# A change to a kernel

A Trainium2 kernel in raw Bass. Each change is traced through the code before it is run; then its result is given, and at the end why.

## The inputs

From the reference program:

~~~python
D_MODEL = 1024
BATCH = 1
SEQ = 256
DEPTH = 2
D_A = 512
CONV_WIDTH = 3
H_B = 4
DK_B = 128
DV_B = 128
D_BK = H_B * DK_B
D_BV = H_B * DV_B
HGRN_CHUNK = 16
G_C = 4
GC_CH = 128
D_C = G_C * GC_CH
SGU_CHUNK = 128
D_FF = 2816
N_EXPERTS = 8
TOP_K = 2
D_FF_EXPERT = 2816
N_DENSE = (DEPTH + 1) // 2
N_MOE = DEPTH // 2
N_IN = 3 * D_A + 2 * D_BK + 2 * D_BV + 2 * D_C + 3 * D_MODEL
EPS = 1e-6
LB_FLOOR = 1e-30
kernel_name = "hybrid_conv_hgrn2_gmlp_moe_adaln"
_drawn_inputs = setup_inputs
def setup_inputs(seed: int = 0) -> dict:
    key = jax.random.key(seed)
    ks = jax.random.split(key, 32)
    f32 = jnp.float32
    def nrm(k, shape, scale):
        return jax.random.normal(k, shape, f32) * scale
    return {
        "x": nrm(ks[0], (BATCH, SEQ, D_MODEL), 1.0),
        "c": nrm(ks[1], (BATCH, D_MODEL), 1.0),
        "ada_w": nrm(ks[2], (DEPTH, D_MODEL, 6 * D_MODEL), D_MODEL ** -0.5),
        "ada_b": nrm(ks[3], (DEPTH, 6 * D_MODEL), 0.02),
        "norm_mix_w": 1.0 + nrm(ks[4], (DEPTH, D_MODEL), 0.02),
        "norm_ffn_w": 1.0 + nrm(ks[5], (DEPTH, D_MODEL), 0.02),
        "w_in": nrm(ks[6], (DEPTH, D_MODEL, N_IN), D_MODEL ** -0.5),
        "conv_w": nrm(ks[7], (DEPTH, CONV_WIDTH, D_A), CONV_WIDTH ** -0.5),
        "hgrn_lb_logits": nrm(ks[8], (DEPTH, D_BK), 0.5),
        "hgrn_norm_w": 1.0 + nrm(ks[9], (DEPTH, D_BV), 0.02),
        "sgu_norm_w": 1.0 + nrm(ks[10], (DEPTH, D_C), 0.02),
        "sgu_w": nrm(ks[11], (DEPTH, G_C, SGU_CHUNK, SGU_CHUNK), SGU_CHUNK ** -0.5),
        "sgu_b": 1.0 + nrm(ks[12], (DEPTH, G_C, SGU_CHUNK), 0.1),
        "w_br_a": nrm(ks[13], (DEPTH, D_A, D_MODEL), D_A ** -0.5),
        "w_br_b": nrm(ks[14], (DEPTH, D_BV, D_MODEL), D_BV ** -0.5),
        "w_br_c": nrm(ks[15], (DEPTH, D_C, D_MODEL), D_C ** -0.5),
        "w_o": nrm(ks[16], (DEPTH, D_MODEL, D_MODEL), D_MODEL ** -0.5),
        "ffn_w1": nrm(ks[17], (N_DENSE, D_MODEL, D_FF), D_MODEL ** -0.5),
        "ffn_w3": nrm(ks[18], (N_DENSE, D_MODEL, D_FF), D_MODEL ** -0.5),
        "ffn_w2": nrm(ks[19], (N_DENSE, D_FF, D_MODEL), D_FF ** -0.5),
        "moe_router_w": nrm(ks[20], (N_MOE, D_MODEL, N_EXPERTS), D_MODEL ** -0.5),
        "moe_router_b": nrm(ks[21], (N_MOE, N_EXPERTS), 0.01),
        "moe_w1": nrm(ks[22], (N_MOE, N_EXPERTS, D_MODEL, D_FF_EXPERT), D_MODEL ** -0.5),
        "moe_w3": nrm(ks[23], (N_MOE, N_EXPERTS, D_MODEL, D_FF_EXPERT), D_MODEL ** -0.5),
        "moe_w2": nrm(ks[24], (N_MOE, N_EXPERTS, D_FF_EXPERT, D_MODEL), D_FF_EXPERT ** -0.5),
        "final_norm_w": 1.0 + nrm(ks[25], (D_MODEL,), 0.02),
    }
def setup_inputs(seed=0):
    import zlib
    import numpy as np
    out = dict(_drawn_inputs(seed))
    spreads = {}
    factors = {'hgrn_lb_logits': 3.821,
     'hgrn_norm_w': 14.009,
     'sgu_norm_w': 17.71,
     'moe_router_b': 33.455,
     'final_norm_w': 7.944,
     'norm_ffn_w': 3.29}
    for name, (base, spread) in spreads.items():
        noise = np.random.default_rng([zlib.crc32(name.encode()), seed]).standard_normal(out[name].shape)
        drawn = base * np.exp(spread * noise) if base else spread * noise
        out[name] = __import__('jax').numpy.asarray(drawn.astype(out[name].dtype))
    for name, factor in factors.items():
        out[name] = (out[name] * factor).astype(out[name].dtype)
    return out
~~~

## The kernel

This version passes the check below. Parts that the changes do not touch are left out, as marked.

~~~python
from contextlib import ExitStack
import concourse.bass as bass
from concourse import mybir
P = 128
F32 = mybir.dt.float32
F32R = mybir.dt.float32r
I32 = mybir.dt.int32
U32 = mybir.dt.uint32
U8 = mybir.dt.uint8
ALU = mybir.AluOpType
ACT = mybir.ActivationFunctionType
AX_X = mybir.AxisListType.X
T = 256
TT = T // P
D = 1024
KD = D // P
HB = 4
FF = 2816
NF = FF // P
# ... lines 20 to 32 left out
COLS = {n: 512 * c for c, n in enumerate(["ab", "ac", "ah", "q", "f", "i", "g", "u", "v"])}
# ... lines 34 to 36 left out
BRANCHES = ["a", "c", "b"]
WO_ORDER = [(0, 0), (1, 0), (0, 1), (1, 1), (2, 0), (2, 1), (3, 0), (3, 1)]
ADA_B, LB_ROW, NA_ROWS = 0, 96, 104
NMIX, NFFN, CONV, HNW, SNW, NB_ROWS = 0, 16, 32, 56, 64, 72
PIECE = 1024
GROUPS = [list(range(4 * g, min(4 * g + 4, NF))) for g in range(-(-NF // 4))]
WIDE_ROWS = [0, 1]
TAIL, MIXED = 4, 5
HID = 2 * KD * len(WIDE_ROWS) + KD + KD // 2
NPC = HID + NF
MIXED0 = HID - KD // 2
RAW = 11
SPL = 6
AHEAD = SPL - 1
assert NPC % RAW == 0 and NPC % SPL == 0 and NPC % 3 == 0
NADA = 6 * DEPTH
START = [(s, h, p) for h in range(2) for s in (1, 0) for p in range(4)]
DIRECT = [(1, 0, 2), (0, 0, 2)]
# ... lines 55 to 71 stand in the diff
TURNED = [20, 20, 36, 36, HID]
ROUTE_AT = [12, 18, 24, 32]
# ... lines 74 to 80 stand in the diff
    plan = [("c", "D")] + [(("x", j), "A") for j in range(4)] + [(("vec", 0), "A")]
    for l in range(DEPTH):
        for g in HEAD_GROUPS:
            plan += [((l, g, j), "A" if g in ("f", "ab", "ac", "i", "u") else "D") for j in range(2)]
            if l == 0 and g == "q":
                plan += [(("wt", 0), "D"), (("wt", 1), "D")]
        for b in BRANCHES:
            for hh in range(2):
                plan += [((l, "gate" + b, 2 * hh + tt), "A") for tt in range(TT)]
                plan += [((l, "y" + b, 2 * hh + tt), "D") for tt in range(TT)]
        plan += [((l, "wo", j), "D") for j in range(4)]
        if l == 0:
            plan += [(("ffn", j), "D") for j in range(NF)] + [(("mod", s), "D") for s in NORM_SUMS]
    plan += [(("xtok", j), "A") for j in range(3)] + [("logits", "D")]
    plan += [(("htok", j), "A") for j in range(4)] + [(("xtok", 3), "A"), ("rank", "D")]
    plan += [(("g2", j), "A") for j in range(2)]
    return plan
def event_plan():
    plan = []
    for l in range(DEPTH):
        if l == 0:
            plan += [((0, "norm1"), "A"), (("half", 0), "D"), (("half", 1), "D")]
        else:
# ... lines 104 to 113 stand in the diff
UNITS = unit_plan()
EVENTS = event_plan()
UNIT_AT = {k: n for n, (k, _) in enumerate(UNITS)}
EVENT_AT = {k: n for n, (k, _) in enumerate(EVENTS)}
def unit_signals():
    used = direct = 0
    signal = {}
    for key, _ in UNITS:
        kind = key[1] if len(key) == 3 and isinstance(key, tuple) else key[0]
        if kind in START_GROUPS and key[0] == 0:
            used += 1
            signal[key] = ("used", used, used)
        elif kind in ("i", "v", "ffn", "gatea", "gateb", "gatec", "ya", "yb", "yc"):
            used += (2 if kind[0] == "y" else 4) if key[-1] % 2 == 0 else 0
            signal[key] = ("used", used, used)
# ... lines 129 to 131 left out
        else:
            direct += 1
            used += NF if key == ("mod", NORM_SUMS[0]) else 0
# ... lines 135 to 138 left out
def dense_pieces():
    sections = iter(ADA_ORDER)
    out = []
    def section():
        s = next(sections)
        return [(("ada", k), "ada_w", s // 6, k * P, (s % 6) * D, PIECE) for k in range(KD)]
    section(), section()
    for h in range(2):
        for piece in START:
            s, half, p = piece
            if half == h:
                kind = ("mod", DIRECT.index(piece)) if piece in DIRECT else ("start", PRODUCTS.index(piece))
# ... lines 151 to 153 left out
    for l in range(DEPTH):
        for g in HEAD_GROUPS:
            if l == 0 and g in START_GROUPS:
                pass
            elif g in ("i", "v"):
                out += [("split", "w_in", l, q * 256, COLS[g], 512) for q in range(4)]
            else:
                out += [("split", "w_in", l, q * 512, COLS[g] + 256 * j, 256) for j in range(2) for q in range(2)]
            if g == "f":
                two = section()
            if g == "f" and l:
                out += two[:4]
            if g == "ab" and l == 0:
                out[-2:] = two[:2] + out[-2:] + two[2:4]
# ... lines 168 to 174 stand in the diff
                out += [("split", "w_br_" + b, l, q * 256, 512 * hh, 512) for q in range(2)]
        out += [("split", "w_o", l, q * 512, 256 * j, 256) for j, q in WO_ORDER]
        if l == 0:
            ada = sum((section() for _ in FFN_ADA), [])
            for pair in range(NF // 2):
                out += [("split", w, 0, q * 512, 256 * pair, 256) for w in ("ffn_w1", "ffn_w3") for q in range(2)]
                out += ada[:FFN_TAKE[pair]]
                ada = ada[FFN_TAKE[pair]:]
            assert not ada
            ada = sum((section() for _ in DOWN_ADA), [])
            for f in range(NF):
                out += [("split", "ffn_w2", 0, f * P, 0, PIECE)] + ada[:DOWN_TAKE[f]]
                ada = ada[DOWN_TAKE[f]:]
    assert next(sections, None) is None
# ... lines 189 to 191 left out
SPLIT_POS = [pos for pos, p in enumerate(PIECES) if p[0] == "split"]
ADA_POS = [pos for pos, p in enumerate(PIECES) if p[0][0] in ("ada", "start")]
MOD_POS = [pos for pos, p in enumerate(PIECES) if p[0][0] == "mod"]
# ... lines 195 to 198 left out
ADA_DONE = {s: START_ADA + KD * n for n, s in enumerate(s for s in ADA_ORDER if s != 1)}
FFN_END = SIGNAL["ffn", NF - 1][2]
FILL_FROM = FFN_END - 10
ZERO_AT = {SPLIT_POS[FILL_FROM + 2 * n]: b for n, b in enumerate(ZERO_BLOCKS)}
assert len(SPLIT_POS) == NSPLIT and len(ADA_POS) == NADA * KD - len(DIRECT)
def emptied(plan, upto, who):
    return sum(1 for _, w in plan[:upto + 1] if w == who)
def program(nc, x, c, ada_w, ada_b, norm_mix_w, norm_ffn_w, w_in, conv_w, lb_logits, hgrn_norm_w,
# ... lines 207 to 209 left out
    with ExitStack() as ctx:
        def sb(name, shape, dt=F32):
            return ctx.enter_context(nc.sbuf_tensor(name, shape, dt))
        def sem(name):
            return ctx.enter_context(nc.semaphore(name))
# ... lines 215 to 221 left out
        with ExitStack() as dense:
            hS = dense.enter_context(nc.sbuf_tensor("hS", [P, 2, KD, T], F32R))
            merged = dense.enter_context(nc.sbuf_tensor("merged", [P, KD, T], F32))
        hidE = sb("hidE", [P, 2, NF, CAP], F32R)
        sb("spare", [P, 3 * KD * T - 2 * NF * CAP])
        xE = yS[:, :, :, :].rearrange("p a b t -> p a (b t)").rearrange("p a (k s) -> p a k s", k=KD)
        adacc = sb("adacc", [P, D])
        xT = sb("xT", [P, KD, T])
        sig = sb("sig", [P, 4, 512])
        with ExitStack() as ffn:
            hid_hi = ffn.enter_context(nc.sbuf_tensor("hid_hi", [P, NF + 2, T], F32R))
# ... lines 233 to 272 left out
        FB, KB, QB, GB, QT, KT, ITOK, AB, AC, AH = (work[:, j, :] for j in range(10))
        VTOK, UB, GS, YB, OSQ, OSD = AB, AC, KB, FB, KT, QT
        hid_lo = [hid_16[:, f, :] for f in range(16)] \
            + [yS[:, f // HB, f % HB, :] for f in range(NF - 16)]
        h_back = xE
        xrow = sig[:, :, :].rearrange("p a b -> p (a b)").rearrange("p (t d) -> p t d", t=TT)
        stackA = merged[:, 0, 0:P]
        stackB = merged[:, 1, 0:P]
        stackC = merged[:, 2, 0:P]
        wrow = AC.rearrange("p (l g s) -> p l g s", l=DEPTH, g=HB)
        def whole(n):
            return work[:, (0, 1, 2, 6)[n], :]
        htok = work[:, 0:2, :]
        oacc = work[:, 4:6, :]
        ye = work[:, 6, :]
        scf = sc[:, :, :, :].rearrange("p a b c -> p (a b c)")
        gwT = scf[:, 0:T]
# ... lines 290 to 296 stand in the diff
        fwbc = adacc[:, :]
        xrow1 = work[:, 9, :]
        yg = work[:, 0:4, :]
        xrows = nc.dram_tensor("token_rows", (XROWS, D), F32, kind="Internal").ap()
        yrows = nc.dram_tensor("expert_rows", (YROWS, D), F32, kind="Internal").ap()
        s_small = sem("small_loaded")
        s_x = sem("x_loaded")
        s_more = sem("later_small_loaded")
        s_fw = sem("finalw_loaded")
        s_out = sem("out_stored")
        s_fhi = sem("ffn_tile_high")
        s_flo = sem("ffn_tile_low")
        s_sqsum = sem("squares_summed")
        s_dn = sem("down_first_bank_of_pair_ready")
        s_dx = sem("down_first_bank_of_pair_added")
# ... lines 312 to 325 left out
        s_ev = sem("event_ready")
        s_eA = sem("act_event_emptied")
        s_eD = sem("dve_event_emptied")
# ... lines 329 to 368 left out
        s_lo = sem("dve_low_parts")
        s_used = sem("pieces_used")
        s_silu = sem("hidden_silu_rows")
        s_hrow = sem("hidden_rows_ready")
        s_turn = sem("hidden_rows_turned")
        s_hhi = sem("hidden_high_ready")
        s_hlo = sem("hidden_low_ready")
        s_gath = sem("next_tokens_turned")
        s_tok = sem("first_tokens_gathered")
        s_xhi = sem("tokens_high_ready")
        s_xlo = sem("tokens_low_ready")
        s_sct = sem("scatter_results")
        s_add = sem("scatter_added")
        s_gate = sem("last_gates_turned")
# ... lines 383 to 389 stand in the diff
            (stackA[LB_ROW:LB_ROW + 8, :], lb_logits.rearrange("l (r p) -> (l r) p", p=P)),
            (stackB[NMIX:NMIX + 16, :], norm_mix_w.rearrange("l (r p) -> (l r) p", p=P)),
            (stackB[NFFN:NFFN + 16, :], norm_ffn_w.rearrange("l (r p) -> (l r) p", p=P)),
            (stackB[CONV:CONV + 24, :], conv_w.rearrange("l w (r p) -> (l w r) p", p=P)),
            (stackB[HNW:HNW + 8, :], hgrn_norm_w.rearrange("l (r p) -> (l r) p", p=P)),
            (stackB[SNW:SNW + 8, :], sgu_norm_w.rearrange("l (r p) -> (l r) p", p=P)),
        ]
        more_small = [
            (wrow.rearrange("p l g s -> p (l g) s"), sgu_w.rearrange("l g t s -> t (l g) s")),
            (sgub[:, :, :, :].rearrange("p l g t -> p (l g t)"),
             sgu_b.rearrange("(a l) g t -> a (l g t)", a=1).to_broadcast([P, DEPTH * HB * P])),
            (rtw[:, :, :], router_w[0].rearrange("(k p) e -> p k e", p=P)),
            (rtb[:, :], router_b.to_broadcast([P, NE])),
        ]
        @block.sync
        def _(sp):
# ... lines 406 to 409 left out
            ordinal = {pos: n for n, pos in enumerate(SPLIT_POS)}
            ada_n = {pos: n for n, pos in enumerate(ADA_POS)}
            def released(pos):
# ... lines 413 to 415 left out
                elif use[0] in ("ada", "start"):
# ... lines 417 to 419 left out
            for pos, (_, name, l, row, col, cols) in enumerate(PIECES):
# ... lines 421 to 440 left out
            def item_sources(e):
# ... lines 442 to 450 left out
                return src + [(1, w2[f * P:(f + 1) * P, :].rearrange("(k p) n -> p k n", p=P)) for f in range(NF)]
# ... lines 452 to 462 left out
            def first_pieces(i, e):
                for n, (k, src) in enumerate(item_sources(e)[:RAW]):
# ... lines 465 to 467 left out
            def other_pieces(i, e):
                for n, (k, src) in list(enumerate(item_sources(e)))[RAW:]:
# ... lines 470 to 472 left out
            for n, (k, src) in enumerate(item_sources(0)[:RAW]):
# ... lines 474 to 486 left out
            done = 0
            for tt in range(TT):
                for o in FINAL[tt]:
                    done += 1
                    sp.wait_ge(s_fin, done)
                    sp.dma_start(out[0, tt * P:(tt + 1) * P, o], oacc[:, tt, o]).then_inc(s_out, 16)
            sp.wait_ge(s_out, 16 * done)
        @block.gpsimd
        def _(pool):
# ... lines 496 to 524 left out
            pool.wait_ge(s_ev, EVENT_AT[("ada", 9)] + 1)
            pool.dma_start(fwbc, final_norm_w.rearrange("(a d) -> a d", a=1).to_broadcast([P, D])).then_inc(s_fw, 16)
            pool.wait_ge(s_idx, 1)
            pool.wait_ge(s_uA, emptied(UNITS, UNIT_AT[("htok", 3)], "A"))
# ... lines 529 to 552 left out
        def _(pe):
            units, events, pieces = [0], [0], [0]
            def open_unit(key):
                n = units[0]
                assert UNITS[n][0] == key, (key, UNITS[n])
                if n >= 4:
                    who = UNITS[n - 4][1]
                    pe.wait_ge(s_uA if who == "A" else s_uD, emptied(UNITS, n - 4, who))
                units[0] += 1
                return psU[n % 4]
            def open_event(key):
                n = events[0]
                assert EVENTS[n][0] == key, (key, EVENTS[n])
                if n >= 2:
                    who = EVENTS[n - 2][1]
                    pe.wait_ge(s_eA if who == "A" else s_eD, emptied(EVENTS, n - 2, who))
                events[0] += 1
                return psA[2 * (n % 2)], psA[2 * (n % 2) + 1]
# ... lines 571 to 626 left out
            def turn_merged(l, i, bank):
# ... lines 628 to 630 left out
                for m in range(2):
                    col = (2 * i + m) % 4 * P
                    for tt in range(TT):
                        row = merged[:, 4 * (i // 2) + 2 * tt:4 * (i // 2) + 2 * tt + 2, :].rearrange("p a b -> p (a b)")
# ... lines 635 to 647 left out
            def ada_sum(s, bank=None, ks=range(KD)):
                pe.wait_ge(s_afree, ADA_DONE[s])
                if bank is None:
                    bank = open_unit(("mod", s)) if s in NORM_SUMS else open_event(("ada", s))[0]
                acc = accumulator(s)
                for k in ks:
                    last = mm(bank[:, k:k + 1], acc[:, k * P:(k + 1) * P], ones[:, 0:1], True, True)
                if ks[-1] == KD - 1:
                    last.then_inc(s_unit if s in NORM_SUMS else s_ev, 1)
# ... lines 657 to 670 left out
            def half_section(s, h):
                acc = ada1 if s else adacc
                bank = psA[2 * (EVENT_AT["half", h] % 2) + 1 - s]
                first = (s, h) not in [piece[:2] for piece in DIRECT]
                pe.wait_ge(s_afree, max(i for i, piece in enumerate(PRODUCTS) if piece[:2] == (s, h)) + 1)
# ... lines 676 to 688 left out
            def start_units():
                keys = [(0, g, j) for g in START_GROUPS for j in range(2)]
                banks = []
                for n, key in enumerate(keys):
# ... lines 693 to 696 left out
                    for m in range(2):
                        for k in range(4):
                            if n == 0 and m == 0 and k % 2 == 0:
                                pe.wait_ge(s_hf, k // 2 + 1)
                            mm(banks[n][:, m * T:(m + 1) * T], whole(n)[:, k * 256 + m * P:k * 256 + (m + 1) * P],
                               merged[:, k, :], m == 0 and k == 0, False)
                    if n == 2:
                        open_event(("half", 1))
# ... lines 705 to 708 left out
                for n, key in enumerate(keys):
# ... lines 710 to 716 left out
            def level(l, j):
# ... lines 718 to 721 left out
                banks = open_event((l, "lev", j))
                for h in range(HB):
                    o = slice(h * P, (h + 1) * P)
                    if j == 0:
                        mm(banks[0][:, o], KB[:, h * T:h * T + P], QB[:, h * T:h * T + P], True, True)
                        last = mm(banks[1][:, o], KT[:, HB * P + h * P:HB * P + (h + 1) * P], QB[:, h * T + P:(h + 1) * T], True, True)
                    elif j < NLEV - 1:
                        last = mm(banks[0][:, o], KT[:, o], QT[:, o], True, True)
                    else:
                        last = mm(banks[0][:, o], KT[:, h * T:h * T + P], QT[:, h * T + P:(h + 1) * T], True, True)
                last.then_inc(s_ev, 1)
            def sgu_mix(l):
                pe.wait_ge(s_uD, emptied(UNITS, UNIT_AT[(l, "v", 1)], "D"))
                banks = open_event((l, "sgu"))
# ... lines 736 to 741 left out
            def attend(l):
                pe.wait_ge(s_eD, emptied(EVENTS, EVENT_AT[(l, "lev", NLEV - 1)], "D"))
                pe.wait_ge(s_uA, emptied(UNITS, UNIT_AT[(l, "i", 1)], "A"))
                banks = open_event((l, "o"))
# ... lines 746 to 753 left out
            def head_stat(l):
                pe.wait_ge(s_osq, l + 1)
                banks = open_event((l, "ostat"))
# ... lines 757 to 759 left out
            def mixer(l):
                if l == 0:
                    bank, _ = open_event((0, "norm1"))
                    open_event(("half", 0))
# ... lines 764 to 779 left out
                    if l == 0 and g in START_GROUPS:
                        continue
                    rows = g in ("i", "v")
                    run = project_rows(lambda j: (l, g, j), g == "i") if rows else \
                        project(lambda j: (l, g, j), chunk if g == "f" else None)
                    for j in run:
                        if lev < NLEV and (g, j) not in NO_LEVEL:
                            level(l, lev)
                            lev += 1
                        if (g, j) == ("u", 0):
                            sgu_mix(l)
                            attend(l)
                        if (g, j) == ("g", 0):
                            head_stat(l)
                for n, b in enumerate(BRANCHES):
# ... lines 795 to 802 stand in the diff
                        if hh == 0:
                            pe.wait_ge(s_yl, 3 * l + n + 1)
                        half_rows(banks, 2, yS)
                    if n == 0:
                        ada_sum(6 * l + 2)
                def chunk_m(k):
                    if k % 2 == 0:
                        pe.wait_ge(s_ml, 4 * l + k // 2 + 1)
                wo = {}
                for j, q in WO_ORDER:
                    if q == 0:
                        wo[j] = open_unit((l, "wo", j))
                    w = next_split()
                    for m in range(2):
                        if (j, q, m) == (1, 0, 1):
                            turn_merged(l, 2, spare0)
                            turn_merged(l, 3, spare1)
                        for kk in range(4):
                            if j == 0 and m == 0:
                                chunk_m(4 * q + kk)
                            last = tile(wo[j][:, m * T:(m + 1) * T], w, 4 * q + kk, kk * 256 + m * P,
# ... lines 824 to 832 stand in the diff
                    for which in range(2):
                        for q in range(2):
                            w = next_split()
                            if (pair, which, q) == (0, 0, 0):
                                stream(banks[0], FILL_NORM)
                            order = [(m, kk) for m in range(2) for kk in range(4)]
                            if pair == 0 and which == 0:
                                order = [(m, kk) for kk in range(4) for m in range(2)]
                            for m, kk in order:
                                k = 4 * q + kk
                                if pair == 0 and which == 0 and m == 0:
                                    pe.wait_ge(s_h, KD + k + 1)
# ... lines 845 to 852 stand in the diff
                        four = list(banks)
                    else:
                        four += list(banks)
                def down(f, w, ms):
                    for m in ms:
                        for wp, hp in PASSES:
                            last = mm(four[m // 2][:, (m % 2) * T:(m % 2 + 1) * T], w[wp][:, m * P:(m + 1) * P],
                                      hid_lo[f] if hp else hid_hi[:, f, :], f == 0 and m % 2 == 0 and (wp, hp) == (0, 0),
                                      f == NF - 1 and (wp, hp) == PASSES[-1])
                    return last
                for f in range(BANKWISE):
                    pe.wait_ge(s_flo, f + 1)
                    w = next_split()
                    down(f, w, range(KD)).then_inc(s_used, 1)
                pe.wait_ge(s_flo, NF)
                ws = [next_split() for _ in range(BANKWISE, NF)]
                for j in range(4):
                    if j == 3:
                        stat, _ = open_event((1, "norm1"))
                    for f, w in zip(range(BANKWISE, NF), ws):
                        if j == 3:
                            down(f, w, (6,))
                            last = down(f, w, (7,))
                            last.then_inc(s_used if f < NF - 1 else s_ev, 1)
# ... lines 877 to 880 left out
                scale = open_unit(("mod", NORM_SUMS[0]))
                ada_sum(NORM_SUMS[0], scale, range(5))
                stat_sum(stat, 1).then_inc(s_used, 1)
                stat_pair(stat, 3, 3)
                ada_sum(NORM_SUMS[0], scale, range(5, KD))
                for s in NORM_SUMS[1:]:
                    ada_sum(s)
# ... lines 888 to 926 left out
            stream(bank, FILL_LOGITS)
            for k in range(KD):
                if k % 2 == 0:
                    pe.wait_ge(s_hh, 3 * KD + k + 2)
                for tt in range(TT):
                    last = mm(bank[:, tt * 8 * NE:(tt + 1) * 8 * NE], merged[:, k, tt * P:(tt + 1) * P],
                              rtw[:, k:k + 1, :].to_broadcast([P, 8, NE]), k == 0 and tt == 0, k == KD - 1)
            last.then_inc(s_unit, 1)
            for j in range(4):
                turn_rows("htok", merged, j)
# ... lines 937 to 971 left out
            pe.wait_ge(s_uA, emptied(UNITS, UNIT_AT[("htok", 3)], "A"))
            gather(open_event("gather0"))
            assert (units[0], events[0], pieces[0]) == (len(UNITS), len(EVENTS), NSPLIT)
            pe.wait_ge(s_uA, emptied(UNITS, len(UNITS), "A"))
            pe.wait_ge(s_items, 1)
            n_items = pe.value_load(nitem[0:1, 0:1], min_val=NE, max_val=MAXI)
            with pe.Fori(0, n_items) as i:
# ... lines 979 to 996 left out
                for r in WIDE_ROWS:
                    for which in range(2):
                        if r:
                            pe.wait_ge(s_hrow if which else s_silu, i * len(GROUPS) + 2)
                        for k in range(KD):
                            if (r, which) == (0, 0) and k % 4 == 0:
                                pe.wait_ge(s_xlo, i * 2 + (k // 4 + 1))
                            for g in TURN_AT.get(n, ()):
# ... lines 1005 to 1008 left out
                for which in range(2):
                    pe.wait_ge(s_hrow if which else s_silu, i * len(GROUPS) + 3)
                    for q in range(KD // 2):
                        for g in TURN_AT.get(n, ()):
# ... lines 1013 to 1024 left out
                for f in range(NF):
# ... lines 1026 to 1032 left out
                    piece(n, lambda xs, k: hidE[:, xs, k, :],
                          [(Y_BANKS[half][0:CAP, :], f, slice(half * 512, (half + 1) * 512), f == 0, f == NF - 1)
# ... lines 1035 to 1046 left out
        def _(act):
# ... lines 1048 to 1092 left out
            def std(o, i, n):
                return act.activation(o, i, ACT.Sqrt, scale=1.0 / n, bias=eps[:, :])
            def start_norm():
# ... lines 1096 to 1098 left out
                for h in range(2):
                    high_parts(h)
                    act.wait_ge(s_eD, emptied(EVENTS, EVENT_AT["half", h], "D"))
                    for k in range(4 * h, 4 * h + 4):
                        act.wait_ge(s_xr, k + 1)
                        ins = act.activation(hS[:, 0, k, :] if h else merged[:, k, :], merged[:, k, :], ACT.Identity,
# ... lines 1105 to 1107 left out
                    for k in (0, 2) if h == 0 else ():
                        act.wait_ge(s_hf, k // 2 + 1)
                        copy(hS[:, 0, k:k + 2, :].rearrange("p a b -> p (a b)"),
                             merged[:, k:k + 2, :].rearrange("p a b -> p (a b)")).then_inc(s_hh, 2)
                high_parts(4)
            def norm(l, second):
                used = SIGNAL[l, "wo", 3][2] if second else FFN_END + NF if l else 0
# ... lines 1115 to 1127 left out
                bank, _ = event((l, "norm2" if second else "norm1"))
                std(rstd[:, :], bank[:, 0:T], D).then_inc(s_eA, 1)
                high_parts(used + (SPL if second else 4))
                for k in range(KD):
# ... lines 1132 to 1134 left out
                    dst = merged[:, k, :] if experts else hS[:, 0, k, :]
                    ins = act.activation(dst, merged[:, k, :], ACT.Identity, bias=mod[:, l, sh:sh + 1])
# ... lines 1137 to 1139 left out
            def branch_high(l, n):
                act.wait_ge(s_y, 3 * l + n + 1)
                src = {"a": AH, "c": UB, "b": YB}[BRANCHES[n]]
                copy(yS[:, 0, :, :].rearrange("p a b -> p (a b)"), src).then_inc(s_yh, 1)
            def mixer(l):
# ... lines 1145 to 1148 left out
                for g in HEAD_GROUPS:
                    for j in range(2):
# ... lines 1151 to 1153 left out
                        if g == "f":
                            act.activation(half(FB, j), bank[:, :], ACT.Sigmoid)
                            act.activation(half(KB, j), bank[:, :], ACT.Sigmoid, scale=-1.0).then_inc(s_uA, 1)
# ... lines 1157 to 1179 left out
                spares = [psA[2 * (EVENT_AT[e] % 2) + 1] for e in (("ada", 6 * l + 4), (l, "norm2"))]
# ... lines 1181 to 1183 left out
                for n, b in enumerate(BRANCHES):
                    if n:
                        act.wait_ge(s_used, SIGNAL[l, "y" + BRANCHES[n - 1], 3][1])
# ... lines 1187 to 1208 left out
            for f in range(NF):
# ... lines 1210 to 1213 left out
            ffn_high(NF - 1)
            high_parts(FFN_END + NF)
# ... lines 1216 to 1242 left out
            def item(i, first):
# ... lines 1244 to 1255 left out
                for n in range(NPC):
                    if n >= first:
                        item_high(i, n)
                    if first and n == AHEAD:
                        act.wait_ge(s_prob, 1)
                        act.activation(prob[:, 0:2], cur[:, 0:2], ACT.Sigmoid)
                        act.activation(prob[:, 2:4], cur[:, 0:2], ACT.Sigmoid, scale=-1.0).then_inc(s_prob, 1)
# ... lines 1263 to 1286 left out
        def _(dve):
# ... lines 1288 to 1341 left out
            link(dve.memset(lbs[:, 0, 1, :], 1.0))
            link(dve.memset(lbs[:, 0, 2, :], LB_FLOOR))
            unit_done("c")
            def lower_bounds():
                dve.wait_ge(s_cact, 2)
                dve.wait_ge(s_rows, 1)
                link(TS(lbs[:, 1, 0, :], lbs[:, 1, 0, :], 0.0, 1.0, ALU.max, ALU.min))
                settle()
                link(TS(lbs[:, 1, 1, :], lbs[:, 1, 0, :], -1.0, 1.0, ALU.mult, ALU.add))
                link(TS(lbs[:, 1, 2, :], lbs[:, 1, 0, :], LB_FLOOR, None, ALU.max))
                settle()
            def product(s, k):
                n = ADA_DONE[s] - KD + k
                pos = ADA_POS[n]
# ... lines 1356 to 1364 stand in the diff
                else:
                    dve.wait_ge(s_afree, n)
                    STT(acc, raw[:, pos % RAW, :], cact[:, k:k + 1], acc, ALU.mult, ALU.add).then_inc(s_afree, 1)
            def modulate(s):
                l, part = s // 6, s % 6
                unit_sum = s in NORM_SUMS
                if unit_sum:
                    dve.wait_ge(s_unit, SIGNAL["mod", s][1])
                bank = psU[UNIT_AT["mod", s] % 4] if unit_sum else event(("ada", s))[0]
                dst = mod[:, l, 8 * part:8 * part + 8]
                TTN(dst, bank[:, 0:KD], vecs[:, ADA_B + 8 * s:ADA_B + 8 * s + 8],
                    ALU.add).then_inc(s_uD if unit_sum else s_eD, 1)
                if part in (1, 4):
                    second = part // 4
                    if unit_sum:
                        unit_done(("mod", s))
                    else:
                        dve.wait_ge(s_eD, emptied(EVENTS, EVENT_AT[("ada", s)], "D"))
                    w = BV + (NFFN if second else NMIX) + KD * l
                    STT(wm[:, l, second, :], dst, 1.0, vecs[:, w:w + KD], ALU.add, ALU.mult).then_inc(s_mod, 1)
# ... lines 1385 to 1392 left out
            def norm(l, second):
                if second:
                    low_parts(SIGNAL[l, "wo", 3][2] + AHEAD)
                    modulate(6 * l + 4)
                else:
                    modulate(NORM_SUMS[0])
                dve.wait_ge(s_eA, emptied(EVENTS, EVENT_AT[(l, "norm2" if second else "norm1")], "A"))
                link(dve.reciprocal(rstd[:, :], rstd[:, :]))
                modulate(6 * l + 3 if second else NORM_SUMS[1])
                dve.wait_ge(s_mod, 2 * l + 2 + second)
                settle()
                for k in range(KD):
                    STT(merged[:, k, :], xT[:, k, :], wm[:, l, second, k:k + 1], rstd[:, :], ALU.mult,
# ... lines 1406 to 1411 left out
            def start_products(ns):
                for n in ns:
                    s, h, p = PRODUCTS[n]
                    pos = ADA_POS[n]
                    acc = (ada1 if s else adacc[:, :])[:, 512 * h:512 * (h + 1)]
# ... lines 1417 to 1441 left out
            def start_chunks(h, ks):
                dve.wait_ge(s_mod, h + 1)
                for k in ks:
                    STT(merged[:, k, :], xT[:, k, :], wm[:, 0, 0, k:k + 1], rstd[:, :], ALU.mult,
                        ALU.mult).then_inc(s_xr, 1)
            def start_norm():
# ... lines 1448 to 1460 left out
                dve.wait_ge(s_eA, emptied(EVENTS, EVENT_AT[(0, "norm1")], "A"))
# ... lines 1462 to 1473 left out
                for k in (0, 2):
                    dve.wait_ge(s_hh, k + 2)
                    TTN(hS[:, 1, k:k + 2, :].rearrange("p a b -> p (a b)"), merged[:, k:k + 2, :].rearrange("p a b -> p (a b)"),
                        hS[:, 0, k:k + 2, :].rearrange("p a b -> p (a b)").bitcast(F32), ALU.subtract).then_inc(s_h, 2)
            def norm_low(l, second, k):
# ... lines 1479 to 1481 left out
                STT(hS[:, 1, k, :], merged[:, k, :], mod[:, l, sh:sh + 1], hS[:, 0, k, :].bitcast(F32),
# ... lines 1483 to 1485 left out
            def prepare(l, j):
                h = 2 ** (j - 1)
                F, G, q, k, qt, kt = (b.rearrange("p (n c h) -> p n c h", c=2, h=h) for b in (FB, GB, QB, KB, QT, KT))
# ... lines 1489 to 1496 left out
                for tt in range(TT):
                    kp, qp = (b[:, 0:HB * P].rearrange("p (a t) -> p a t", a=HB) for b in (KT, QT))
# ... lines 1499 to 1540 left out
            SIG0 = [0, 4 + NF]
# ... lines 1542 to 1547 left out
            def mixer(l):
                if l:
                    norm(l, 0)
                    modulate(DOWN_ADA[0])
                    for k in range(4):
                        product(6 * l + 2, k)
# ... lines 1554 to 1560 left out
                for h in range(HB):
                    if h % 2 == 0:
                        lows_beside((l, "f", h // 2))
                    dve.wait_ge(s_uA, emptied(UNITS, UNIT_AT[(l, "f", h // 2)], "A"))
# ... lines 1565 to 1568 left out
                link(dve.tensor_copy(KT[:, HB * P:2 * HB * P].rearrange("p (a t) -> p a t", a=HB),
# ... lines 1570 to 1574 left out
                if l == 0:
                    turn_gating()
                    low_parts(8)
                    for k in range(4):
                        product(2, k)
# ... lines 1580 to 1583 left out
                for j in range(2):
                    bank = unit((l, "ah", j))
                    dve.wait_ge(s_uA, emptied(UNITS, UNIT_AT[(l, "ac", j)], "A"))
# ... lines 1587 to 1629 left out
                              vecs[:, w:w + 1], sgub[:, l, g:g + 1, :].to_broadcast([P, TT, P]), ALU.mult, ALU.add)
                    if g < HB - 1:
                        link(ins)
                ins.then_inc(s_eD, 1)
                dve.wait_ge(s_eD, emptied(EVENTS, EVENT_AT[(l, "sgu")], "D"))
                for k in range(4, KD):
                    product(6 * l + 2, k)
                    if k == 5:
                        lows_beside((l, "u", 1))
                dve.wait_ge(s_uA, emptied(UNITS, UNIT_AT[(l, "u", 1)], "A"))
                TTN(UB, UB, YB, ALU.mult).then_inc(s_y, 1)
                lows_beside((l, "u", 1))
                def branch_low(n):
                    dve.wait_ge(s_yh, 3 * l + n + 1)
                    src = {"a": AH, "c": UB, "b": YB}[BRANCHES[n]]
# ... lines 1645 to 1655 stand in the diff
                link(dve.reciprocal(half(OSD, 0), half(OSD, 0)))
                low_parts(SIGNAL[l, "g", 0][2] + AHEAD)
                link(dve.reciprocal(half(OSD, 1), half(OSD, 1)))
                gated(l, "g", 1, GS)
                low_parts(SIGNAL[l, "g", 1][2] + SPL)
                settle()
                dve.wait_ge(s_y, 3 * l + 2)
                banks = event((l, "o"))
                link(TTN(half(YB, 0), half(OSD, 0), banks[0][:, :], ALU.mult))
                TTN(half(YB, 1), half(OSD, 1), banks[1][:, :], ALU.mult).then_inc(s_eD, 1)
                settle()
                dve.wait_ge(s_eD, emptied(EVENTS, EVENT_AT[(l, "o")], "D"))
                unit_done((l, "g", 1))
                for h in range(HB):
                    w = BV + HNW + HB * l + h
                    o = slice(h * T, (h + 1) * T)
                    ins = STT(YB[:, o], YB[:, o], vecs[:, w:w + 1], GS[:, o], ALU.mult, ALU.mult)
                ins.then_inc(s_y, 1)
                def merged_low(j):
                    dve.wait_ge(s_mh, 4 * l + j + 1)
                    TTN(hS[:, 1, 2 * j:2 * j + 2, :].rearrange("p a b -> p (a b)"), spares[j % 2][:, :],
                        hS[:, 0, 2 * j:2 * j + 2, :].rearrange("p a b -> p (a b)").bitcast(F32), ALU.subtract).then_inc(s_ml, 1)
                spares = [psA[2 * (EVENT_AT[e] % 2) + 1] for e in (("ada", 6 * l + 4), (l, "norm2"))]
                low_parts(SIGNAL[l, "gatea", 0][2] + 2)
# ... lines 1680 to 1692 stand in the diff
                        bank = unit((l, "y" + b, j))
                        dve.wait_ge(s_uA, emptied(UNITS, UNIT_AT[(l, "gate" + b, j)], "A"))
                        m = merged[:, 2 * j:2 * j + 2, :].rearrange("p a b -> p (a b)")
                        if n == 0:
                            TTN(m, sig[:, j, :], bank[:, :], ALU.mult).then_inc(s_uD, 1)
                        else:
                            TTN(sig[:, j, :], sig[:, j, :], bank[:, :], ALU.mult).then_inc(s_uD, 1)
                            unit_done((l, "y" + b, j))
                            if n == 2:
                                dve.wait_ge(s_mg, 8 * l + j + 1)
                            TTN(m, m, sig[:, j, :], ALU.add).then_inc(s_mg, 1)
                            if n == 2 and j == 3:
                                merged_low(2)
                                merged_low(3)
                    if n == 0:
                        modulate(6 * l + 2)
                dve.wait_ge(s_eD, emptied(EVENTS, EVENT_AT[("ada", 6 * l + 2)], "D"))
                for j in range(4):
                    bank = unit((l, "wo", j))
                    for m in range(2):
                        ch = 2 * j + m
                        ins = STT(xT[:, ch, :], bank[:, m * T:(m + 1) * T], mod[:, l, 16 + ch:17 + ch], xT[:, ch, :],
                                  ALU.mult, ALU.add)
                        if m:
                            ins.then_inc(s_uD, 1)
                        else:
                            link(ins)
                    if j == 2:
                        sum_squares(2 * l)
# ... lines 1722 to 1727 stand in the diff
                TTN(hid_lo[f], sig[:, f % 4, T:2 * T], hid_hi[:, f, :].bitcast(F32), ALU.subtract).then_inc(s_flo, 1)
            done = 0
            for f in range(NF):
                bank = unit(("ffn", f))
                dve.wait_ge(s_sig, 4 + f + 1)
                TTN(sig[:, f % 4, T:2 * T], sig[:, f % 4, 0:T], bank[:, T:2 * T], ALU.mult).then_inc(s_uD, 1)
                if f:
                    ffn_low(f - 1)
# ... lines 1736 to 1743 stand in the diff
            done = 0
            for f in range(NF):
                low_parts(FFN_END + f + 1)
                for _ in range(DOWN_TAKE[f]):
                    product(DOWN_ADA[0], done)
                    done += 1
            dve.wait_ge(s_eD, emptied(EVENTS, EVENT_AT[("ada", 5)], "D"))
            low_parts(FFN_END + NF + SPL - LAST_ROWS)
            for e in range(2):
                for m in range(4):
                    if m == 0:
                        dve.wait_ge(s_dn, e + 1)
                        banks = [psA[2 * (EVENT_AT[f"down{e}"] % 2) + b] for b in range(2)]
                    elif m == 2:
# ... lines 1758 to 1785 left out
            def pair(row):
# ... lines 1787 to 1789 left out
            TTN(pair(LG), bank[:, 0:16 * NE].rearrange("p (t r) -> p t r", t=TT)[:, :, 0:NE],
# ... lines 1791 to 1842 left out
            def row_numbers():
# ... lines 1844 to 1852 left out
                link(TTN(pair(GATE), pair(POS), base[0], ALU.add))
                settle()
                for j in range(1, JEX + 1):
                    link(TS(route[:, TMP, :], route[:, POS, :], float(CAP * j), None, ALU.is_gt))
                    settle()
                    link(TTN(pair(TMP), pair(TMP), base[j], ALU.mult))
# ... lines 1859 to 1898 left out
            dve.wait_ge(s_uA, emptied(UNITS, len(UNITS), "A"))
# ... lines 1900 to 1984 left out
~~~

## The check

Each version is built for the chip and then run in the instruction-level simulator with its race detector on. The run must end, and the outputs must be finite and agree with the reference within bounds. A version can fail by a data race, a semaphore race, a deadlock, NaN or inf, wrong values, a read of memory that it has not written, or a refusal by the build. The simulator fills memory that was never written with NaN and refuses most reads of bytes that still belong to an earlier tile.

## Change 1, to the kernel above

~~~diff
--- before.py
+++ after.py
@@ -55,17 +55,17 @@
 PRODUCTS = [piece for piece in START if piece not in DIRECT]
 START_GROUPS = HEAD_GROUPS[:2]
 START_UNITS = [(0, g, j) for g in START_GROUPS for j in range(2)]
-ADA_ORDER = [0, 1, 2, 3, 4, 5, 6, 7, 11, 8, 9, 10]
-FFN_ADA = [5, 6, 7]
+ADA_ORDER = [0, 1, 2, 4, 5, 3, 6, 7, 11, 8, 9, 10]
+BRANCH_ADA = [[4, 5, 3], [None, 9, 10]]
+FFN_ADA = [6, 7]
 DOWN_ADA = [11]
 NORM_SUMS = [7, 6, 11]
 LAST_ROWS = 3
 BANKWISE = NF - LAST_ROWS
 DOWN_TAKE = [int(f % 2 == 0 and f < 2 * KD) for f in range(NF)]
 assert sum(DOWN_TAKE) == KD * len(DOWN_ADA)
-FFN_TAKE = [3, 3, 2] * 3 + [0, 0]
+FFN_TAKE = [2] * 8 + [0] * 3
 assert sum(FFN_TAKE) == KD * len(FFN_ADA)
-FFN_SUM_AT = next(p for p in range(NF // 2) if sum(FFN_TAKE[:p + 1]) >= KD) + 1
 G_W1 = [8, 8, 24, 24, 36, 44]
 G_END = [16, 16, 32, 32, 40, 44]
 TURN_AT = {20: (0, 1), 36: (2, 3), HID: (4,)}
@@ -74,7 +74,7 @@
 GATHER_AT = HID + 8
 FINAL = [[slice(0, D)], [slice(0, D // 2), slice(D // 2, D)]]
 LAST_TURN = 2
-FILL_NORM, FILL_LOGITS = 6, 2
+FILL_NORM, FILL_LOGITS = 1, 2
 FILL_X, FILL_SCALE, FILL_SUM, FILL_SHIFT, FILL_CHUNK = 6, 5, 4, 3, 6
 FILL_LOWER = 11
 def unit_plan():
@@ -104,10 +104,12 @@
             plan += [((1, "norm1"), "A")]
         plan += [((l, "lev", j), "D") for j in range(NLEV)]
         plan += [((l, "sgu"), "D"), ((l, "o"), "D"), ((l, "ostat"), "A")]
-        plan += [(("ada", 6 * l + s), "D") for s in (2, 4)]
-        plan += [((l, "norm2"), "A"), (("ada", 6 * l + 3), "D")]
+        plan += [(("ada", 6 * l + 2), "D")]
         if l == 0:
-            plan += [(("ada", FFN_ADA[0]), "D")]
+            plan += [((0, "norm2"), "A"), (("ada", 4), "D"), (("ada", 3), "D"), (("ada", 5), "D")]
+        else:
+            plan += [(("ada", 10), "D"), ((1, "norm2"), "A"), (("ada", 9), "D")]
+        if l == 0:
             plan += [("down0", "D"), ("down1", "D")]
     plan += [("gather0", "tokens")]
     return plan
@@ -168,7 +170,7 @@
             if g == "u":
                 out += two[4:]
         for b in BRANCHES:
-            ada = section() if b != BRANCHES[0] else []
+            ada = section() if l == 0 or b != BRANCHES[0] else []
             for hh in range(2):
                 for q in range(4):
                     out += [("split", "w_in", l, q * 256, GATE0[b] + 512 * hh, 512)] + ada[4 * hh + q:4 * hh + q + 1]
@@ -290,7 +292,8 @@
         sel = scf[:, 2 * T:2 * T + 4 * CAP].rearrange("p (a t s) -> p a t s", a=2, t=TT)
         ada1 = work[:, 9, :]
         scale_acc = work[:, 3, :]
-        norm_acc = {s: merged[:, 4 * n:4 * n + 4, :].rearrange("p a b -> p (a b)") for n, s in enumerate(NORM_SUMS[:2])}
+        accs = {4: scale_acc, 10: scale_acc, 5: KT,
+                6: merged[:, 0:4, :].rearrange("p a b -> p (a b)"), 7: merged[:, 4:8, :].rearrange("p a b -> p (a b)")}
         factor = work[:, 3, 0:T].rearrange("p (t m) -> p t m", t=TT)
         g2bc = work[:, 7, :]
         g2col = work[:, 8, :]
@@ -383,7 +386,12 @@
         s_ye = sem("expert_rows_ready")
         s_yfirst = sem("expert_first_half_ready")
         def accumulator(s):
-            return scale_acc if s % 6 == 4 else norm_acc.get(s, adacc[:, :])
+            return accs.get(s, adacc[:, :])
+        def sum_before(s):
+            if s == 10:
+                return 4
+            common = [t for t in ADA_ORDER if t != 1 and t not in accs]
+            return common[common.index(s) - 1] if s in common[1:] else None
         block = ctx.enter_context(nc.Block())
         stacks = [
             (stackA[ADA_B:ADA_B + 96, :], ada_b.rearrange("l (r p) -> (l r) p", p=P)),
@@ -795,8 +803,11 @@
                     for hh in range(2):
                         half_rows([open_unit((l, "gate" + b, 2 * hh + tt)) for tt in range(TT)], 4, hS)
                         if (n, hh) == (2, 1):
+                            if l == 0:
+                                stat, spare1 = open_event((0, "norm2"))
                             scale, spare0 = open_event(("ada", 6 * l + 4))
-                            stat, spare1 = open_event((l, "norm2"))
+                            if l:
+                                stat, spare1 = open_event((1, "norm2"))
                             turn_merged(l, 0, spare0)
                             turn_merged(l, 1, spare1)
                         banks = [open_unit((l, "y" + b, 2 * hh + tt)) for tt in range(TT)]
@@ -824,9 +835,12 @@
                                         q == 0 and m == 0 and kk == 0, q == 1 and kk == 3)
                     last.then_inc(s_used, 1)
                 stat_sum(stat, 2 * l)
-                ada_sum(6 * l + 4, scale)
+                ada_sum(6 * l + 4, scale, range(5))
                 stat_pair(stat, 2 * l + 2, 3)
+                ada_sum(6 * l + 4, scale, range(5, KD))
                 ada_sum(6 * l + 3)
+                if l == 0:
+                    ada_sum(5)
             def dense_ffn():
                 for pair in range(NF // 2):
                     banks = [open_unit(("ffn", 2 * pair + m)) for m in range(2)]
@@ -845,8 +859,6 @@
                                 last = tile(banks[m][:, which * T:(which + 1) * T], w, k, kk * 256 + m * P,
                                             k == 0, k == KD - 1)
                             last.then_inc(s_used, 1)
-                    if pair == FFN_SUM_AT:
-                        ada_sum(FFN_ADA[0])
                 for key in ("down0", "down1"):
                     banks = open_event(key)
                     if key == "down0":
@@ -1356,9 +1368,8 @@
                 dve.wait_ge(s_raw[pos % RAW], 16 * (pos // RAW + 1))
                 acc = accumulator(s)
                 if k == 0:
-                    if s > 1 and s % 6 != 4 and s not in norm_acc:
-                        last = [t for t in ADA_ORDER if t != 1 and t % 6 != 4 and t not in norm_acc]
-                        last = last[last.index(s) - 1]
+                    last = sum_before(s)
+                    if last is not None:
                         dve.wait_ge(*((s_unit, SIGNAL["mod", last][1]) if last in NORM_SUMS else
                                       (s_ev, EVENT_AT[("ada", last) if last else ("half", 1)] + 1)))
                     TS(acc, raw[:, pos % RAW, :], cact[:, 0:1], None, ALU.mult).then_inc(s_afree, 1)
@@ -1645,11 +1656,16 @@
                     TTN(yS[:, 1, :, :].rearrange("p a b -> p (a b)"), src,
                         yS[:, 0, :, :].rearrange("p a b -> p (a b)").bitcast(F32), ALU.subtract).then_inc(s_yl, 1)
                 branch_low(0)
+                def first_products(n):
+                    for k in range(2):
+                        product(BRANCH_ADA[l][n], k)
+                if l == 0:
+                    first_products(0)
                 def ada_part(n, ks):
                     gates = SIGNAL[(l, "gate" + BRANCHES[n], 0)][2] - 4
                     for k in ks:
                         low_parts(gates + (min(k + 5, 7) if k < 4 else k + 6))
-                        product(6 * l + 2 + n, k)
+                        product(BRANCH_ADA[l][n], k)
                 low_parts(SIGNAL[l, "g", 0][2] + AHEAD - 1)
                 gated(l, "g", 0, GS)
                 dve.wait_ge(s_eA, emptied(EVENTS, EVENT_AT[(l, "ostat")], "A"))
@@ -1680,13 +1696,13 @@
                 for n, b in enumerate(BRANCHES):
                     if n:
                         branch_low(n)
-                        ada_part(n, range(2 if n == 2 else 0, 4))
+                    if n or l == 0:
+                        ada_part(n, range(2 if n == 2 or l == 0 else 0, 4))
                     for j in range(4):
-                        if n and j == 2:
+                        if j == 2 and (n or l == 0):
                             ada_part(n, range(4, KD))
-                            if n == 1:
-                                for k in range(2):
-                                    product(6 * l + 4, k)
+                            if n == 1 or (n, l) == (0, 0):
+                                first_products(n + 1)
                         if (n, j) == (2, 2):
                             merged_low(0)
                             merged_low(1)
@@ -1722,6 +1738,8 @@
                 settle()
                 unit_done((l, "wo", 3))
                 norm(l, 1)
+                if l == 0:
+                    modulate(5)
             mixer(0)
             def ffn_low(f):
                 dve.wait_ge(s_fhi, f + 1)
@@ -1736,8 +1754,6 @@
                 if f % 2:
                     pair = f // 2
                     for _ in range(FFN_TAKE[pair]):
-                        if done == 2 * KD:
-                            modulate(FFN_ADA[0])
                         product(FFN_ADA[done // KD], done % KD)
                         done += 1
             ffn_low(NF - 1)
~~~

### Trace

1. The hunks, in order.
- Constants: `ADA_ORDER` becomes 0,1,2,4,5,3,6,7,11,8,9,10. `BRANCH_ADA` is new, `FFN_ADA = [6, 7]`, `FFN_TAKE` is 2 for eight pairs, and `FFN_SUM_AT` goes.
- `FILL_NORM` 6 to 1: length of a filler `stream` into `banks[0]`.
- `event_plan`: layer 0 order is ada2, norm2, ada4, ada3, ada5. This changes the `psA` parity, the `s_ev` counts and which of the `s_eA`/`s_eD` counts PE's openings wait for.
- `dense_pieces`: branch "a" of layer 0 also carries an ada section.
- `accs`: section 5 accumulates in `KT` (`work[:, 5]`); 6 and 7 swap halves of `merged`.
- `sum_before`: the wait before `product(s, 0)` overwrites an accumulator.
- PE: the order of opening norm2/ada4, `ada_sum` of the scale split around `stat_pair`, and `ada_sum(5)` moved into `mixer(0)`.
- DVE: `first_products`, `ada_part` by `BRANCH_ADA`, and `modulate(5)` after `norm(0, 1)`.

2. Do pieces and products agree? Sections are drawn as 0,1 (start), 2 (`two`), 4,5,3 (branches a,c,b), 6,7 (FFN), 11 (down), 8, then 9,10 for layer 1's c and b: twelve in all. `sum(FFN_TAKE)` = 16 = 8·2.
DVE, layer 0: `first_products(0)` gives 4:k0,1. At n=0, `ada_part(0, range(2,4))`, then 4..7, then `first_products(1)` gives 5:k0,1. At n=1, `range(2,4)` because `l == 0`, then 4..7, then 3:k0,1. At n=2, 2..7.
Layer 1: n=1 runs 9:k0..7 and then 10:k0,1; n=2 finishes 10. The `s_afree` order matches `ADA_DONE`.

3. Event parity. Let ada2 be event E.
- Layer 0: norm2 E+1, ada4 E+2, ada3 E+3, ada5 E+4, down0 E+5, down1 E+6. The event count is unchanged at five.
- PE opens norm2 (waits for E−1, ostat, on Act), then ada4 (waits for E, emptied by `modulate(2)` at the end of n=0). `spare0` is the ada4 pair and `spare1` the norm2 pair. Act and DVE build `spares` from `EVENT_AT` in the order (ada4, norm2), so the banks agree.

4. Order of the `s_ev` increments. `ada_sum(4, scale, range(5))` ends at k=4 and increments nothing. `stat_pair` follows, then `range(5, KD)` increments: E+1, then E+2, as planned for layer 0. This presumes that `stat_pair` signals norm2; its body is left out.
Layer 1 plans ada10 before norm2, yet `ada_sum(10)` now signals after `stat_pair`. Does DVE read the ada10 bank after the wrong increment? The same PE code serves both layers.
- With F the index of ada10, the first increment (value F+1) comes from `stat_pair`, if it signals.
- `modulate(10)` calls `event(("ada", 10))`, whose index by the plan gives `s_ev >= F+1`. It would then read `bank[:, 0:8]` while matmuls k=5..7 into that bank are unordered with it.
- Before the change the order was the whole `ada_sum` (ada first) and then `stat_pair` (norm2 second), matching the old plan "ada 4, norm2". No other printed line in the old `mixer` increments for norm2: `ada_sum(6*l+3)` follows directly and increments once. `stat_sum` comes earlier and returns its last matmul (`stat_sum(stat, 1).then_inc(s_used, 1)` in `dense_ffn`), with no increment in `mixer`. So norm2's increment is in `stat_pair`.
- In `dense_ffn`, `stat_pair(stat, 3, 3)` is likewise the only candidate for (1, norm1).

5. Layer 1 followed through. PE order: `stat_sum`, ada10 k0..4 into `scale`, `stat_pair` (raises `s_ev` to F+1), ada10 k5..7 (raises it to F+2).
- DVE in `norm(1, 1)` runs `low_parts(...)` and then `modulate(10)`: wait F+1, then `TTN(dst, bank[:, 0:KD], ...)`.
- DVE's earlier waits are `unit((1,"wo",3))`, `settle` and `unit_done`. All concern work before `stat_pair`. `low_parts` concerns weight pieces and could at most rest on an `s_used` from the wo matmuls; its body is left out.
- No printed wait covers the matmuls writing columns 5..7 of `psA[2*(F%2)]`. DVE reads those columns in the same bank that PE writes. The Trainium skill, "PSUM — Partial Sum Buffer", states that two engines in one bank and quadrant at once collide and that readers mostly get wrong data.
- Act's norm2 wait is F+2, later than it needs, which is harmless. The DVE read is unordered on every schedule: a race.

6. Layer 0 consumers. `modulate(4)` waits E+3, which is the k=7 increment. Act's norm2 waits E+2, which is `stat_pair`'s. `ada_sum(3)` opens E+3 after norm2 is emptied by Act's `std`. `ada_sum(5)` opens E+4 after `modulate(4)`. `modulate(5)` runs after `norm`, so the `s_eD` order is 4,3,5 as planned. down0 waits for ada3 and down1 for ada5, with no cycle.

7. `scale_acc` is `work[:, 3]`, which is `GB`. `first_products(0)` now overwrites it just after `branch_low(0)`, and `sum_before(4)` is None. `GB` appears in `prepare`, whose users are mostly left out. The printed PE `level` reads `KB`, `QB`, `KT`, `QT` only. Whether an Act or same-engine access to `GB` is still open here is decided by lines left out.

8. `KT` doubles as `OSQ`. 5:k0 is written at n=0, j=2. By then DVE has waited on `s_eA` for ostat, which Act empties after PE's `head_stat` event completed, so the readers of `KT` in layer 0 are done. The last read, `ada_sum(5)`, is followed by DVE's `modulate(5)` wait, which precedes layer 1's writes to `KT`.

9. `adacc`: `common` = 0,2,3,11,8,9.
- 3:k0 at n=1 waits for ada2's `s_ev`, raised by PE after n=0.
- 11 waits for ada3, 8 for unit ("mod", 11), and 9 for ada8.
- 10 waits for ada4, the last reader of `scale_acc`.
Each overwrite follows the sum that read the buffer.

10. `merged` as accumulator of section 6 starts at f=1, earlier than before (5 came first). Its last readers are Act's `activation` and `norm_low`. DVE reaches f=1 after `unit(("ffn", 1))`, whose matmuls waited on `s_h` up to `KD + 8`, which covers all eight chunks. The dropped `modulate(FFN_ADA[0])` held only the ada5 wait, which now stands earlier.

11. Raw ring: 5:k0 lies one split piece into gate c, hh0, and is awaited at n=0, j=2. After 4:k7 come two "ya" splits, one gate split, 5:k0, one split and 5:k1, so six pieces against `RAW = 11`. The same lookahead is run for section 10; the release lines are left out, and no cycle shows in the printed waits.

12. Weighing. Layer 0 closes on the printed lines, apart from the open `GB` question in step 7, which is only possible. The firm fault is in steps 4 and 5: in layer 1 the plan keeps ada10 before norm2 while PE signals norm2 first. `modulate(10)` therefore passes on `stat_pair`'s increment and reads PSUM columns 5..7 with nothing ordering it after their matmuls. The forecast is a data race on that bank.

Verdict before the run: it fails with a data race (chance of passing: 10 in 100).

### Result

The version failed with a data race.

~~~text
PsumBankConflict: PSUM bank conflict (core 0): DVE READ(psA0) and the earlier PE WRITE(psA0) both use PSUM bank 4, partitions 0-31, and nothing orders them: the earlier instruction is PE instruction #4638 and engine DVE is only synchronized with PE instructions through #4635.
Prior Instruction I-7070 :  PE Matmult out=[dt.float32@psA0_set+7:[[512, 128], [1, 1]]] in=[dt.float32@ones_set:[[128, 128], [1, 1]], dt.float32@work_set+3968:[[10240, 128], [1, 128]]] start_tensor_calc=True stop_tensor_calc=True tile_size=(128, 128) tile_position=(0, 0)  update:S[event_ready]++1
Current Instruction I-11332 : DVE TensorTensor wait:S[event_ready]>=37 out=[dt.float32@mod_set+80:[[96, 128], [1, 8]]] in=[dt.float32@psA0_set:[[512, 128], [1, 8]], dt.float32@vecs_set+80:[[176, 128], [1, 8]]] op=AluOpType.add  update:S[dve_event_emptied]++1
~~~

## Trying a fix

Steps 4 and 5 found this: `S[event_ready]>=37` is ada10's planned count, but `stat_pair` supplies it. PE #4638 is the k=7 matmul into psA0; DVE is ordered only through #4635. Layer 1's sum must signal first, as its unchanged plan and openings require; layer 0 keeps its split.

~~~diff
--- before.py
+++ after.py
@@ -836,7 +836,8 @@
                     last.then_inc(s_used, 1)
                 stat_sum(stat, 2 * l)
-                ada_sum(6 * l + 4, scale, range(5))
+                ada_sum(6 * l + 4, scale, range(KD if l else 5))
                 stat_pair(stat, 2 * l + 2, 3)
-                ada_sum(6 * l + 4, scale, range(5, KD))
+                if l == 0:
+                    ada_sum(4, scale, range(5, KD))
                 ada_sum(6 * l + 3)
                 if l == 0:
~~~

In layer 1 all eight matmuls of ada10 now precede their increment, and `stat_pair` signals norm2 next, as before the change. `modulate(10)` then reads a finished bank. Layer 0 keeps the split with norm2 first in its plan. No count, bank or buffer changes. The remaining risk is a second fault, chiefly in the early write to `GB` or the use of `KT`, whose neighbouring lines are partly left out. That risk looks small. Chance of passing: 86 in 100.

The patched version passed the check.

The run confirms that restoring layer 1's order is enough for the check; the patched version was not run on a chip. It cures the fault, since k = 5, 6, 7 now precede the increment that `modulate(10)` awaits. It gives up the split of the scale sum around `stat_pair` in layer 1, a part of the change. The layer 1 plan and openings are another place to mend. That `stat_pair` signals rested on left-out lines.

## Why change 1 failed

The rule comes from the code: a consumer that waits on `s_ev` waits for its event's plan index plus one, so PE must raise `s_ev` in plan order. A part of a sum that ends before k = 7 signals nothing, because `ks[-1] == KD - 1` fails. Before the change, the unsplit `ada_sum` ran ahead of `stat_pair`, matching the plan.

A chip is exposed too (not run): the Trainium skill, "PSUM — Partial Sum Buffer", states that such an overlap raises a collision error.

The trace in hindsight. Steps 4 and 5 decided it, and both hold: they set PE's order of `s_ev` increments against the layer 1 plan and named the columns 5..7.

Step 4 inferred that `stat_pair` signals norm2 and that `event` waits for index plus one, both bodies being left out; the message bears this out. Steps 5, 7, 10 and 11 also rested on left-out lines. No second fault was named, and none showed. The `GB` doubt of step 7 and the ring lookahead of step 11 stand unchanged in the patched version, where the simulator reported nothing; on a chip they are not run.

To carry over. When a change splits or moves the instruction that increments a counting semaphore whose waits come from a plan index, list the increments in issue order for every layer and compare them with the plan. An assert on the order in which events are opened does not check the order in which they are signalled.
